# A change to a kernel

A Trainium2 kernel in Tile. Each change is traced through the code before it is run; then its result is given, and at the end why.

## The inputs

From the reference program:

~~~python
D_MODEL = 1024
BATCH = 1
SEQ = 512
DEPTH = 1
DEC_BATCH = 1
DEC_SEQ = 32
PAST_LEN = 256
CHUNK = 64
HEAD_DIM = 64
A_HEADS = D_MODEL // HEAD_DIM
A_KV_HEADS = A_HEADS // 4
A_GROUP = A_HEADS // A_KV_HEADS
A_WINDOW = 128
A_PREV = A_WINDOW // CHUNK
B_HEADS = D_MODEL // HEAD_DIM
B_PREV = 8
B_REACH = B_PREV * CHUNK
REL_CLIP = 128
N_REL = 2 * REL_CLIP + 1
D_FF = 2816
CONV_W = 3
EPS = 1e-6
NEG_INF = -1e30
A_Q = A_HEADS * HEAD_DIM
A_KV = A_KV_HEADS * HEAD_DIM
B_W = B_HEADS * HEAD_DIM
N_IN = A_Q + 2 * A_KV + 3 * B_W + 2 * D_MODEL
SPLITS = (A_Q, A_Q + A_KV, A_Q + 2 * A_KV, A_Q + 2 * A_KV + B_W,
          A_Q + 2 * A_KV + 2 * B_W, A_Q + 2 * A_KV + 3 * B_W,
          A_Q + 2 * A_KV + 3 * B_W + D_MODEL)
kernel_name = 'hybrid_swa_sink_chunkband_convffn_step'
_drawn_inputs = setup_inputs
def setup_inputs(seed: int = 0) -> dict:
    key = jax.random.key(seed)
    ks = jax.random.split(key, 22)
    nrm = lambda k, shape, scale: scale * jax.random.normal(k, shape, jnp.float32)
    wa, wb = min(A_WINDOW, PAST_LEN), min(B_REACH, PAST_LEN)
    return {
        'x_prompt': nrm(ks[0], (BATCH, SEQ, D_MODEL), 1.0),
        'x_sample': nrm(ks[1], (DEC_BATCH, DEC_SEQ, D_MODEL), 1.0),
        'cache_a_k': nrm(ks[2], (DEPTH, DEC_BATCH, wa, A_KV_HEADS, HEAD_DIM), 1.0),
        'cache_a_v': nrm(ks[3], (DEPTH, DEC_BATCH, wa, A_KV_HEADS, HEAD_DIM), 1.0),
        'cache_b_k': nrm(ks[4], (DEPTH, DEC_BATCH, wb, B_HEADS, HEAD_DIM), 1.0),
        'cache_b_v': nrm(ks[5], (DEPTH, DEC_BATCH, wb, B_HEADS, HEAD_DIM), 1.0),
        'cache_ffn_conv': nrm(ks[6], (DEPTH, DEC_BATCH, CONV_W - 1, 2 * D_FF), 1.0),
        'norm1_g': 1.0 + nrm(ks[7], (DEPTH, D_MODEL), 0.02),
        'w_in': nrm(ks[8], (DEPTH, D_MODEL, N_IN), D_MODEL ** -0.5),
        'b_gate': nrm(ks[9], (DEPTH, 2 * D_MODEL), 0.02),
        'qn_a_g': 1.0 + nrm(ks[10], (DEPTH, HEAD_DIM), 0.02),
        'kn_a_g': 1.0 + nrm(ks[11], (DEPTH, HEAD_DIM), 0.02),
        'qn_b_g': 1.0 + nrm(ks[12], (DEPTH, HEAD_DIM), 0.02),
        'kn_b_g': 1.0 + nrm(ks[13], (DEPTH, HEAD_DIM), 0.02),
        'sinks_a': nrm(ks[14], (DEPTH, A_HEADS), 0.5),
        'rel_bias_b': nrm(ks[15], (DEPTH, N_REL, B_HEADS), 0.1),
        'w_out': nrm(ks[16], (DEPTH, D_MODEL, D_MODEL), D_MODEL ** -0.5),
        'norm2_g': 1.0 + nrm(ks[17], (DEPTH, D_MODEL), 0.02),
        'w_up': nrm(ks[18], (DEPTH, D_MODEL, 2 * D_FF), D_MODEL ** -0.5),
        'conv_w': nrm(ks[19], (DEPTH, CONV_W, 2 * D_FF), CONV_W ** -0.5),
        'conv_b': nrm(ks[20], (DEPTH, 2 * D_FF), 0.02),
        'w_down': nrm(ks[21], (DEPTH, D_FF, D_MODEL), D_FF ** -0.5),
    }
def setup_inputs(seed=0):
    import zlib
    import numpy as np
    out = dict(_drawn_inputs(seed))
    spreads = {}
    factors = {'norm1_g': 2.822,
     'b_gate': 8.0,
     'qn_a_g': 8.0,
     'kn_a_g': 2.754,
     'qn_b_g': 8.0,
     'kn_b_g': 2.8,
     'sinks_a': 34.472,
     'rel_bias_b': 8.0,
     'norm2_g': 2.814,
     'conv_b': 3.672,
     'cache_a_v': 7.834}
    for name, (base, spread) in spreads.items():
        noise = np.random.default_rng([zlib.crc32(name.encode()), seed]).standard_normal(out[name].shape)
        drawn = base * np.exp(spread * noise) if base else spread * noise
        out[name] = __import__('jax').numpy.asarray(drawn.astype(out[name].dtype))
    for name, factor in factors.items():
        out[name] = (out[name] * factor).astype(out[name].dtype)
    return out
~~~

## The kernel

This version passes the check below. Parts that the changes do not touch are left out, as marked.

~~~python
import heapq
from contextlib import ExitStack, nullcontext
import numpy as np
import concourse.bass as bass
import concourse.tile as tile
from concourse import mybir
F32 = mybir.dt.float32
F32R = mybir.dt.float32r
AF = mybir.ActivationFunctionType
ALU = mybir.AluOpType
PSUM = bass.MemoryType.PSUM
D = 1024
NP = 512
NS = 32
T = NP + NS
HALVES = ((0, 272), (272, 272))
KC = D // 128
HEADS = 16
KV = 4
CA = 128
CB = 256
FF = 2816
UT = 2 * FF // 128
GT = FF // 128
PAIRS = 8
REST = GT - 2 * PAIRS
EARLY = 5
UNITS = PAIRS // 2
H = T // 2
EPS = 1e-6
NEG = -1e30
A_BLK = 80
B_BLK = 96
LN_EXP = "natural_log_exp_and_others"
QA, KA, VA, QB, KB, VB, GA, GB = 0, 8, 10, 12, 20, 28, 36, 44
_names = (("n2", 8), ("bg", 16), ("qk", 4), ("sink", 16), ("sink_s", 4),
          ("cw0", UT), ("cw1", UT), ("cw2", UT), ("cb", UT), ("cc", 2 * UT))
COL, _o = {}, 0
for _n, _w in _names:
    COL[_n] = (_o, _o + _w)
    _o += _w
NCOLS = _o
A_T = [(0, 0, 128, 128)] + [(128 + 256 * (t - 1), 128 * (t - 1), 256, 0) for t in range(1, 4)]
B_OFF = [0, 128, 384, 768]
LAT_FIRST, LAT_ROW = 9.15, 0.35
LAT_SQ, LAT_NORM, LAT_DMA = 2.9, 6.89, 3.63
LAT_Z, LAT_SOFT, LAT_PT = 6.55, 9.34, 4.75
LAT_SOFT_S, LAT_PTS = 8.46, 1.1
PACE_A, PACE_B, PACE_S = 7.09, 5.87, 1.44
WARM = 7
START = "x0a w0 x0b x1 w1 x2 w0 x3 w1 x4 x5 x6 x7"
FIRST = 3
RESCALE = 8
GATES_B = (1, 2, 12, 12)
SOONER = 300
LATER = -300
class Stream:
    def __init__(self, nc):
        self.nc = nc
        self.clock, self.seq, self.next = 0.0, 0, 0.0
        self.tasks, self.heads = [], []
        self.live = {}
    def matmul(self, out, lhsT, rhs, **kw):
        n = 1
        for d in rhs.shape[1:]:
            n *= d
        self.clock += max(n / 2350, 0.108)
        return self.nc.tensor.matmul(out, lhsT=lhsT, rhs=rhs, **kw)
    def transpose(self, out, src, ident):
        self.clock += 0.109
        return self.nc.tensor.transpose(out, src, ident)
    def run(self, gen):
        for wait in gen:
            heapq.heappush(self.tasks, (self.clock + wait, self.seq, gen))
            self.seq += 1
            break
    def queue(self, fetch, start, needs, pace, ahead=0):
        self.heads.insert(len(self.heads) - ahead, [fetch, start, needs, None, pace])
        self.prefetch()
    def reserve(self, name, n, limit):
        while self.live.get(name, 0) + n > limit:
            self.idle()
        self.live[name] = self.live.get(name, 0) + n
    def release(self, name, n):
        self.live[name] -= n
    def prefetch(self):
        for h in self.heads[:2]:
            if h[0] is not None:
                h[3] = h[0]()
                h[0] = None
    def ready(self, now):
        if not self.heads or self.clock < self.next:
            return False
        return all(n and n[0] <= now for n in self.heads[0][2])
    def step(self):
        if self.tasks and self.tasks[0][0] <= self.clock:
            self.run(heapq.heappop(self.tasks)[2])
        elif self.ready(self.clock):
            _, start, _, loaded, pace = self.heads.pop(0)
            self.next = self.clock + pace
            self.run(start(loaded))
            self.prefetch()
    def idle(self):
        before = len(self.tasks), len(self.heads), self.seq
        self.step()
        if before == (len(self.tasks), len(self.heads), self.seq):
            self.clock += 0.1
    def flush(self):
        while self.tasks or self.heads:
            self.idle()
def body(ctx, tc, a, o):
    nc = tc.nc
    pe = Stream(nc)
    mm, transpose = pe.matmul, pe.transpose
    act = nc.scalar.activation
    V, G = nc.vector, nc.gpsimd
    rr = lambda t: t.bitcast(F32)
    const = ctx.enter_context(tc.tile_pool(name="const", bufs=1))
    wp = ctx.enter_context(tc.tile_pool(name="wp", bufs=2))
    xp = ctx.enter_context(tc.tile_pool(name="xp", bufs=1))
    psd = ctx.enter_context(tc.tile_pool(name="psd", bufs=3, space=PSUM))
    psa = ctx.enter_context(tc.tile_pool(name="psa", bufs=5, space=PSUM))
    n1 = const.tile([128, 8], F32, name="n1")
    nc.scalar.preload_act_table_set(LN_EXP)
    def bank(pool):
        return pool.tile([128, 512], F32, name="ps")
    loads = {}
    def load(out, src, kind="x"):
        with tc.issue_after(loads[kind].ins) if kind in loads else nullcontext():
            loads[kind] = nc.sync.dma_start(out=out, in_=src)
    plan = []
    for u in range(13):
        for g in range(4):
            if GATES_B[g] == u:
                plan += [GB + 2 * g, GB + 2 * g + 1]
        if u < 4:
            if u % 2 == 0:
                plan += [KA + u // 2, VA + u // 2]
            plan += [QA + 2 * u, QA + 2 * u + 1, GA + 2 * u, GA + 2 * u + 1]
        elif u < 12:
            plan += [QB + u - 4, KB + u - 4, VB + u - 4]
    sources = [a["w_in"][m] for m in plan] + [a["w_out"][m] for m in range(8)]
    ffn = len(sources)
    gate_order = list(range(2 * PAIRS, GT)) + [j + e * PAIRS for j in range(PAIRS) for e in range(2)]
    for i in gate_order:
        sources += [a["w_up"][i], a["w_up"][GT + i]]
    sources += [a["w_down"][m] for m in range(KC * REST // 8)]
    W = {}
    state = {"prepped": 0, "used": 0}
    def prep(n):
        raw = wp.tile([128, 1024], F32, name="w_raw", bufs=2)
        hi = wp.tile([128, 1024], F32R, name="w_hi")
        lo = wp.tile([128, 1024], F32R, name="w_lo")
        W[n] = (hi, lo)
        cuts = (0, 256, 1024) if n < 2 else (0, 1024)
        for c in map(slice, cuts, cuts[1:]):
            load(raw[:, c], sources[n][:, c])
            if n < ffn:
                G.tensor_scalar(hi[:, c], raw[:, c], 1.0, 1.0, ALU.mult, ALU.mult)
            else:
                nc.scalar.copy(hi[:, c], raw[:, c])
            V.tensor_tensor(lo[:, c], raw[:, c], rr(hi)[:, c], ALU.subtract)
            yield
    def prep_next():
        with tc.high_priority(LATER):
            for _ in prep(state["prepped"]):
                pass
        state["prepped"] += 1
    def weights():
        n = state["used"]
        state["used"] += 1
        while state["prepped"] < min(n + 3, len(sources)):
            prep_next()
        return W.pop(n)
    def triple(ps, w, k, c0, cn, first, last):
        ks = slice(128 * k, 128 * k + 128)
        xs, xl = (x[:, c0:c0 + cn] for x in moving[k])
        mm(ps[:, :cn], lhsT=w[0][:, ks], rhs=xs, start=first, stop=False)
        mm(ps[:, :cn], lhsT=w[0][:, ks], rhs=xl, start=False, stop=False)
        mm(ps[:, :cn], lhsT=w[1][:, ks], rhs=xs, start=False, stop=last)
    assert FIRST + 2 <= RESCALE
    moving = [None] * KC
    early, norm_done, scaled = [], [], []
    def dense(evac, pool=None):
        if not norm_done:
            return dense_first(evac)
        if early:
            pool = psa
            early.clear()
        w = weights()
        for s, (c0, cn) in enumerate(HALVES):
            ps = bank(pool or psd)
            for k in range(KC):
                triple(ps, w, k, c0, cn, k == 0, k == KC - 1)
                if k == KC - 1:
                    evac(s, c0, cn, ps[:, :cn])
                if xt:
                    rescale(state["used"], s, k)
                pe.step()
    def rescale(n, s, k):
        if n == RESCALE - 1 and k % 2 == 0:
            j = 4 * s + k // 2
            with tc.issue_after(state["left"].ins):
                V.tensor_tensor(xt[j], xt[j], rstd, ALU.mult)
        half = HALVES[0] if (n, s) == (RESCALE, 1) else HALVES[1] if (n, s) == (RESCALE + 1, 0) else None
        if half:
            c = slice(half[0], half[0] + half[1])
            row_split(k, xt[k][:, c], "n1", *(t[:, c] for t in moving[k]))
            if k == KC - 1:
                scaled.append(n)
                if n > RESCALE:
                    xt.clear()
    def interleaved(halves, ks):
        for k in ks:
            for ps, w, s in halves:
                triple(ps, w, k, *HALVES[s], k == 0, k == KC - 1)
                pe.step()
# ... lines 218 to 227 left out
        for i, (ps, _, s) in enumerate(halves):
            c0, cn = HALVES[s]
            early[i // 2][0](s, c0, cn, ps[:, :cn])
    def leave(z, ps, c0, cn):
        if not scaled:
            state["left"] = V.tensor_tensor(z, ps, rstd[:, c0:c0 + cn], ALU.mult)
            return state["left"]
        return nc.scalar.copy(z, ps)
    cols = const.tile([128, NCOLS], F32, name="cols")
    def col(name, i):
        return n1[:, i:i + 1] if name == "n1" else cols[:, COL[name][0] + i:COL[name][0] + i + 1]
    ident = const.tile([128, 128], F32, name="ident")
    ones = const.tile([128, 128], F32R, name="ones")
    V.memset(rr(ones), 1.0 / D)
    bdiag = const.tile([128, 128], F32R, name="bdiag")
# ... lines 243 to 245 left out
    eps = const.tile([128, 1], F32, name="eps")
    V.memset(eps, EPS)
    gains = const.tile([128, 4], F32, name="gains")
    qk0 = COL["qk"][0]
    def newton(st, cn, pool):
        y = pool.tile([128, 272], F32, name="t_y")[:, :cn]
        act(y, st, AF.Ln, bias=eps)
        act(y, y, AF.Exp, scale=-0.5)
        b = pool.tile([128, 272], F32, name="t_b")[:, :cn]
        act(b, y, AF.Square)
        V.scalar_tensor_tensor(b, st, eps, b, ALU.add, ALU.mult)
        return b, y
    def row_split(k, x, gname, h=None, l=None):
        if h is None:
            h = xp.tile([128, T], F32R, name=f"xh{k}")
            l = xp.tile([128, T], F32R, name=f"xl{k}")
        act(h, x, AF.Identity, scale=col(gname, k))
        V.scalar_tensor_tensor(l, x, col(gname, k), rr(h), ALU.mult, ALU.subtract)
        return h, l
    class RowNorm:
        def __init__(self, slots, tmp):
            self.slots, self.tmp, self.n, self.sums = slots, tmp, 0, []
            self.r = xp.tile([128, T], F32, name="rstd")
        def row(self, x, e):
            q = self.slots.tile([128, T], F32, name="s")
# ... lines 271 to 282 left out
        def finish(self):
            yield LAT_FIRST if xt else LAT_ROW
            with tc.high_priority(SOONER):
                for c0, cn in HALVES:
                    st = bank(psa)[:, :cn]
                    mm(st, lhsT=rr(ones), rhs=self.sum[:, c0:c0 + cn], start=True, stop=True)
                    rs = self.r[:, c0:c0 + cn]
                    b, y = newton(st, cn, self.tmp)
                    V.scalar_tensor_tensor(rs, b, -3.0, y, ALU.add, ALU.mult)
                    V.tensor_scalar(rs, rs, -0.5, 1.0, ALU.mult, ALU.mult)
            norm_done.append(True)
    mix = ctx.enter_context(ExitStack())
    sp = mix.enter_context(tc.tile_pool(name="sp", bufs=19, side="right"))
    att = ctx.enter_context(ExitStack())
    ap = att.enter_context(tc.tile_pool(name="ap", bufs=2))
    slot = lambda dt=F32: sp.tile([128, T], dt, name="s")
# ... lines 299 to 301 left out
        mm(warm, lhsT=zeros[:, :128], rhs=zeros[:, :512], start=i == 0, stop=i == WARM - 1)
# ... lines 303 to 305 left out
    for step in START.split():
# ... lines 307 to 309 left out
        else:
            c = {"": slice(0, T), "a": slice(0, HALVES[0][1]), "b": slice(HALVES[0][1], T)}[step[2:]]
            load(xt[n][:, c], a["x"][n][:, c])
            if c.start == 0:
                moving[n] = [xp.tile([128, T], F32R, name=f"x{p}{n}") for p in "hl"]
# ... lines 315 to 326 left out
    def head_norm(gi, write):
        def task(s, c0, cn, ps):
            z = ap.tile([128, 272], F32, name="z", bufs=4)[:, :cn]
            sq = ap.tile([128, 272], F32, name="t_sq", bufs=2)[:, :cn]
            sqh = ap.tile([128, 272], F32R, name="t_sqh")[:, :cn]
            sql = ap.tile([128, 272], F32R, name="t_sql")[:, :cn]
# ... lines 333 to 345 left out
            zn = ap.tile([128, 272], F32, name="zn")[:, :cn]
# ... lines 347 to 349 left out
        def evac(s, c0, cn, ps):
            pe.run(task(s, c0, cn, ps))
        return evac
    def split(dst_hi, dst_lo, src, e=V):
        nc.scalar.copy(dst_hi, src)
        e.tensor_tensor(dst_lo, src, rr(dst_hi), ALU.subtract)
    def dup(t, own, other):
        nc.sync.dma_start(out=rr(t)[other], in_=rr(t)[own])
    def pair_rows():
        return ((0, slice(0, 64), slice(64, 128)), (1, slice(64, 128), slice(0, 64)))
    def load_q(stacks, sample, ready):
        def write(s, c0, cn, zn):
            n = min(cn, NP - c0)
            for hh, own, other in pair_rows():
                q = stacks[hh]
                nc.scalar.copy(q[own, c0:c0 + n], zn[own, :n])
                V.tensor_tensor(q[other, c0:c0 + n], zn[own, :n], rr(q)[own, c0:c0 + n], ALU.subtract)
            if s == 1:
                sample(zn[:, NP - c0:NP - c0 + NS])
                ready.append(pe.clock + LAT_NORM)
        return write
# ... lines 371 to 386 left out
        def evac(s, c0, cn, ps):
            leave(z[:, c0:c0 + cn], ps, c0, cn)
            if s == 1:
                pe.run(task())
        return evac
    def softmax(p, tiles, mx, sinkcol):
        n = len(tiles)
        nm = ap.tile([128, 4], F32, name="nm", bufs=3)[:, :n]
        V.tensor_scalar(nm, mx, -1.0, 1.0, ALU.mult, ALU.mult)
        sm = ap.tile([128, 4], F32, name="sm", bufs=4)[:, :n]
        for t, sl in enumerate(tiles):
            act(p[:, sl], p[:, sl], AF.Exp, bias=nm[:, t:t + 1], accum_out=sm[:, t:t + 1])
        if sinkcol is not None:
            es = ap.tile([128, 4], F32, name="es", bufs=3)[:, :n]
            act(es, nm, AF.Exp, bias=sinkcol)
            V.tensor_tensor(sm, sm, es, ALU.add)
        rc = ap.tile([128, 4], F32, name="rc", bufs=3)[:, :n]
        V.reciprocal(rc, sm)
        for t, sl in enumerate(tiles):
            G.tensor_scalar(p[:, sl], p[:, sl], rc[:, t:t + 1], 1.0, ALU.mult, ALU.mult)
    def scores(out, lhs, rhs, bias, floor, mx):
        ps = bank(psa)
        n = len(lhs)
        for i in range(n):
            mm(ps[:, :rhs[i].shape[1]], lhsT=lhs[i], rhs=rhs[i], start=i == 0, stop=i == n - 1)
        ps = ps[:, :out.shape[1]]
        V.tensor_tensor_reduce(out=out, in0=ps, in1=bias, op0=ALU.add, op1=ALU.max, scale=1.0,
                               scalar=floor, accum_out=mx)
    def transposed(p, blocks, n):
        ps = bank(psa)
        for src, dst in blocks:
            transpose(ps[:, dst:dst + 128], p[:, src:src + 128], ident)
        h = ap.tile([128, 512], F32R, name="pt_h", bufs=3)
        l = ap.tile([128, 512], F32R, name="pt_l", bufs=3)
        nc.scalar.copy(h[:, :n], ps[:, :n])
        V.tensor_tensor(l[:, :n], ps[:, :n], rr(h)[:, :n], ALU.subtract)
        return h, l
    def fold(po, dst, hh, n):
        own, other = ((slice(0, 64), slice(64, 128)), (slice(64, 128), slice(0, 64)))[hh]
        t = ap.tile([128, 512], F32, name="t_o", bufs=2)
        nc.scalar.copy(t[own, :n], po[other])
        V.tensor_tensor(dst[own], po[own], t[own, :n], ALU.add)
    def fetch(name, i, cols, src):
        t = ap.tile([128, cols], F32, name=name)
        v = t[:, :src.shape[1]]
        load(v, src, "bias")
        return v
    def attend_prompt(q, kh, kl, bias, floor, sinkcol, geo, groups, vt, hh, dst, dh, scored, done):
        p = ap.tile([128, 1280], F32, name="p")
        mx = ap.tile([128, 4], F32, name="mx", bufs=4)
        tiles = []
        for t, (pc, k0, n, bc) in enumerate(geo):
# ... lines 439 to 447 left out
        for blocks, n, _ in groups:
# ... lines 449 to 453 left out
        for (h, l), (_, _, prods) in zip(pts, groups):
# ... lines 455 to 462 left out
    def attend_sample(lhs, rhs, bias, floor, sinkcol, nb, rows, pv, dst, scored, done):
        n = nb * rows
        p = ap.tile([128, 288], F32, name="p_s", bufs=1)[:, :n]
        mx = ap.tile([128, 1], F32, name="mx_s")
# ... lines 467 to 471 left out
        ps = bank(psa)[:rows, :nb * 128]
        for b in range(nb):
            transpose(ps[:, 128 * b:128 * b + 128], p[:, rows * b:rows * b + rows], ident)
        pt = ap.tile([128, 3, 128], F32, name="pts", bufs=2)[:rows, :nb]
# ... lines 476 to 496 left out
    def after(x, y):
        tc.add_manual_dep(x.ins, y.ins.name,
                          mybir.DependencyInfo(mybir.DependencyClass.Sync, mybir.DependencyReason.DATA),
                          reason="batch")
    def gates(base, ids, done):
        zs, evs = [], []
        for i in ids:
            z = slot()
            def evac(s, c0, cn, ps, z=z):
                evs.append(leave(z[:, c0:c0 + cn], ps, c0, cn))
# ... lines 507 to 516 left out
    class Join:
        def __init__(self, n, fn):
            self.n, self.fn, self.zs = n, fn, None
        def gate(self, zs):
            self.zs = zs
            self.one()
        def one(self):
            self.n -= 1
            if self.n == 0:
                self.fn(self.zs)
    def load_ka(t):
        pe.reserve("k", 4, 8)
        pe.reserve("ks", 2, 2)
        kh = [ap.tile([128, NP], F32R, name="k", bufs=8) for _ in range(2)]
        kl = [ap.tile([128, NP], F32R, name="k", bufs=8) for _ in range(2)]
        sh = [ap.tile([128, 288], F32R, name="ks_hi")[:, :NS + CA] for _ in range(2)]
        sl = [ap.tile([128, 288], F32R, name="ks_lo")[:, :NS + CA] for _ in range(2)]
        raw = ap.tile([128, CB], F32, name="c_k", bufs=1)[:, :CA]
# ... lines 535 to 553 left out
    def load_va(t):
        pe.reserve("v", 2, 4)
        pe.reserve("vs", 2, 6)
        vt = ap.tile([128, 4, 2, 2, 64], F32R, name="v")
        vs = ap.tile([128, 3, 128], F32, name="v_s", bufs=3)[:A_BLK, :2]
        ready = []
        dense(load_v(vt, vs, a["ca_v"][t], o["va"][t], NP - CA, ready))
        return vt, vs, ready
    joins = [Join(4, None) for _ in range(KC)]
    def gates_b(g):
        def done(zs):
            for u in range(2):
                joins[2 * g + u].gate(zs[u])
        gates(8, (2 * g, 2 * g + 1), done)
    def gates_at(u):
        for g in range(4):
            if GATES_B[g] == u:
                gates_b(g)
    def group_a(j, ka, va):
        half = j % 2
        kh, kl, vt, vs = ka[0][half], ka[1][half], va[0], va[1]
        qsam = ap.tile([128, 4, NS], F32R, name="q_sa")
        oa = [slot() for _ in range(2)]
        def join(gz):
            for u in range(2):
                G.tensor_tensor(gz[u], gz[u], oa[u], ALU.mult)
                gate_part[2 * j + u] = gz[u]
        both = Join(6, join)
# ... lines 582 to 584 left out
        def scored():
            pe.release("q", 1)
            kuse.one()
        def finished():
            vuse.one()
            both.one()
        def finished_s():
            pe.release("vs", 1)
            both.one()
        for u in range(2):
            pe.reserve("q", 2, 5)
            st2 = [ap.tile([128, NP], F32R, name="q", bufs=5) for _ in range(2)]
            ready = []
            qready.append(ready)
            def sample(zn, u=u):
                for hh, own, other in pair_rows():
                    h = 2 * u + hh
                    nc.scalar.copy(qsam[own, h], zn[own])
                    V.tensor_tensor(qsam[other, h], zn[own], rr(qsam)[own, h], ALU.subtract)
            for hh in range(2):
                h = 4 * j + 2 * u + hh
                def start(bias, u=u, hh=hh, st2=st2, h=h):
                    sc = col("sink", h)
                    return attend_prompt(st2[hh], kh, kl, bias, sc, sc, a_geo, a_groups, vt, half,
                                         oa[u], hh, scored, finished)
                pe.queue(lambda h=h: fetch("bias", h, 512, a["alibi"][h]), start, (ready, ka[2], va[2]), PACE_A)
            dense(head_norm(0, load_q(st2, sample, ready)))
        def pv(po, pt):
            for hh, own, _ in pair_rows():
                for b in range(2):
                    mm(po[own], lhsT=vs[:, b, 64 * half:64 * half + 64],
                       rhs=pt[:, b].rearrange("p (u h q) -> p u h q", u=2, h=2)[:, :, hh, :],
                       start=b == 0, stop=b == 1, skip_group_check=True)
# ... lines 618 to 630 left out
    qs_hi = [const.tile([128, 128], F32R, name=f"qs_hi{i}") for i in range(4)]
    qs_lo = [const.tile([128, 128], F32R, name=f"qs_lo{i}") for i in range(4)]
    for x in qs_hi + qs_lo:
        V.memset(rr(x), 0.0)
    def pair_b(i, ob, one):
# ... lines 636 to 638 left out
        st2 = [ap.tile([128, NP], F32R, name="q", bufs=5) for _ in range(2)]
        qr, kr, vr = [], [], []
        def sample(zn):
            for hh, own, _ in pair_rows():
                c = 64 * (i % 2) + 32 * hh
                split(qs_hi[u][own, c:c + NS], qs_lo[u][own, c:c + NS], zn[own])
# ... lines 645 to 647 left out
        kh = [ap.tile([128, NP], F32R, name="k", bufs=8) for _ in range(2)]
        kl = [ap.tile([128, NP], F32R, name="k", bufs=8) for _ in range(2)]
        ks_hi = ap.tile([128, 288], F32R, name="ks_hi")
        ks_lo = ap.tile([128, 288], F32R, name="ks_lo")
        raw = ap.tile([128, CB], F32, name="c_k", bufs=1)
# ... lines 653 to 669 left out
        vt = ap.tile([128, 4, 2, 2, 64], F32R, name="v")
        vs = ap.tile([128, 3, 128], F32, name="v_s", bufs=3)[:B_BLK]
        def scored():
            pe.release("q", 1)
            pe.release("k", 2)
        def finished():
            pe.release("v", 1)
            one()
        for hh in range(2):
            def start(bias, hh=hh):
                return attend_prompt(st2[hh], kh[hh], kl[hh], bias, -3.0e38, None, b_geo, b_groups, vt, hh,
                                     ob, hh, scored, finished)
# ... lines 682 to 684 left out
    def group_b(g):
        obs = [slot(), slot()]
        def join(i, u):
            def run(z):
                (G if i < 6 else V).tensor_tensor(z, z, obs[u], ALU.mult)
                V.tensor_tensor(z, z, gate_part[i], ALU.add)
                h, l = slot(F32R), slot(F32R)
                split(h, l, z)
                mixed[i] = (h, l)
            return run
        for u in range(2):
            joins[2 * g + u].fn = join(2 * g + u, u)
        def scored_s():
            pe.release("ks", 2)
            pe.release("qs", 2)
        def finished_s():
            pe.release("vs", 4)
            for u in range(2):
                joins[2 * g + u].one()
        pairs = []
# ... lines 705 to 708 left out
        def pv(po, pt):
            for u in range(2):
                for hh, own, _ in pair_rows():
                    h = 2 * u + hh
                    for b in range(3):
                        mm(po[own, u], lhsT=pairs[u][0][:, b, own], rhs=pt[:, b, NS * h:NS * h + NS],
                           start=b == 0, stop=b == 2, skip_group_check=True)
        lhs, rhs = [], []
        for u in range(2):
            v = (2 * g + u) % 4
            lhs += [qs_hi[v], qs_hi[v], qs_lo[v]]
            rhs += [pairs[u][1], pairs[u][2], pairs[u][1]]
        pe.queue(lambda: fetch("bias_s", g, 288, a["rel_s"][g]),
                 lambda bias: attend_sample(lhs, rhs, bias, -3.0e38, None, 3, B_BLK, pv,
                                            obs, scored_s, finished_s),
                 pairs[1][3], PACE_S, 2)
    for g in range(4):
        group_b(g)
    gates_at(12)
    lag = 2
    w0, w1 = weights(), weights()
    halves = [(bank(psd), w0, 0), (bank(psd), w0, 1), (bank(psd), w1, 0), (bank(psa), w1, 1)]
    for k in range(KC):
        while mixed[k] is None:
            pe.idle()
        moving[k] = mixed[k]
        interleaved(halves[:2], (k,))
        if k >= lag:
# ... lines 737 to 741 left out
    fp = att.enter_context(tc.tile_pool(name="fp", bufs=50, reuse_waits="tile"))
    ft = att.enter_context(tc.tile_pool(name="ft", bufs=1, reuse_waits="tile"))
    x1 = [fp.tile([128, T], F32, name="s") for _ in range(KC)]
    for m in range(KC):
        load(x1[m], a["x"][m])
    norm = RowNorm(fp, ft)
    rstd2 = norm.r
    rows = [None] * KC
    def residual(m):
        def evac(s, c0, cn, ps):
            xs = x1[m][:, c0:c0 + cn]
            V.tensor_tensor(xs, ps, xs, ALU.add)
            if s == 1:
                rows[m] = row_split(m, x1[m], "n2")
                norm.row(x1[m], lambda k, n: V)
        return evac
    for i, (ps, _, s) in enumerate(halves):
        c0, cn = HALVES[s]
        residual(i // 2)(s, c0, cn, ps[:, :cn])
    for m in range(2, KC):
        dense(residual(m))
    moving[:] = rows
    norm_done.clear()
    mix.close()
    gp = mix.enter_context(tc.tile_pool(name="gp", bufs=19, side="right", reuse_waits="tile"))
    us = [ft.tile([128, T + 2], F32, name=f"u{i}") for i in range(2)]
    for u in us:
        V.memset(u[:, 0:2], 0.0)
    state_u = ft.tile([128, UT, 4], F32, name="state_u")
    gated = []
    carry = ft.tile([128, UT, 2], F32, name="carry")
    per = lambda name: cols[:, slice(*COL[name])]
    state_c = per("cc").rearrange("p (m r) -> p m r", r=2)
    t = ft.tile([128, UT], F32, name="t_c")
    late_g = lambda *x: tc.keep_in_program_order(G.tensor_tensor(*x))
    for r in range(2):
        late_g(carry[:, :, r], per("cw0"), state_c[:, :, r], ALU.mult)
        late_g(carry[:, :, r], carry[:, :, r], per("cb"), ALU.add)
    late_g(t, per("cw1"), state_c[:, :, 1], ALU.mult)
    late_g(carry[:, :, 0], carry[:, :, 0], t, ALU.add)
    def conv(m, n, done):
        u = us[n % 2]
        def evac(s, c0, cn, ps):
            V.tensor_tensor(u[:, 2 + c0:2 + c0 + cn], ps, rstd2[:, c0:c0 + cn], ALU.mult)
            if s == 0:
                return
            G.tensor_scalar(state_u[:, m, 0:2], u[:, NP:NP + 2], 1.0, 1.0, ALU.mult, ALU.mult)
            G.tensor_scalar(state_u[:, m, 2:4], u[:, T:T + 2], 1.0, 1.0, ALU.mult, ALU.mult)
            c = fp.tile([128, T], F32, name="s")
            act(c, u[:, 0:T], AF.Identity, scale=col("cw0", m), bias=col("cb", m))
            V.scalar_tensor_tensor(c, u[:, 1:T + 1], col("cw1", m), c, ALU.mult, ALU.add)
            G.tensor_scalar(c[:, NP:NP + 1], carry[:, m, 0:1], 1.0, 1.0, ALU.mult, ALU.mult)
            G.tensor_scalar(c[:, NP + 1:NP + 2], u[:, NP + 2:NP + 3], col("cw1", m), carry[:, m, 1:2],
                            ALU.mult, ALU.add)
            V.scalar_tensor_tensor(c, u[:, 2:T + 2], col("cw2", m), c, ALU.mult, ALU.add)
            done(c)
        dense(evac, psa if n % 2 else psd)
    rest, pairs = [], []
    homes = [gp] * 19 + [fp] * (7 * EARLY + 2 * REST - 19) + [f"x{p}{k}" for k in range(KC) for p in "hl"]
    def home():
        h = homes.pop(0) if homes else fp
        return xp.tile([128, T], F32R, name=h) if isinstance(h, str) else h.tile([128, T], F32R, name="s")
    def make_pair(v1, v2):
        b11, b12, b21, b22 = (v[:, c:c + H] for v in (v1, v2) for c in (0, H))
        t13, t24 = (fp.tile([128, T], F32, name="s") for _ in range(2))
        first, *wide = home(), (home(), home()), (home(), home()), (home(), home())
        nc.scalar.copy(first[:, :H], b11)
        V.tensor_tensor(first[:, H:], b11, rr(first)[:, :H], ALU.subtract)
        split(*wide[0], v2)
        V.tensor_tensor(t13[:, :H], b11, b12, ALU.subtract)
        V.tensor_tensor(t13[:, H:], b12, b22, ALU.subtract)
        split(*wide[1], t13)
        V.tensor_tensor(t24[:, :H], b22, t13[:, :H], ALU.add)
        V.tensor_tensor(t24[:, H:], b21, t24[:, :H], ALU.subtract)
        split(*wide[2], t24)
        ops = {"b11": (first[:, :H], first[:, H:])}
        for names, hl in zip((("b21", "b22"), ("t1", "t3"), ("t2", "t4")), wide):
            for e, name in enumerate(names):
                ops[name] = tuple(x[:, e * H:e * H + H] for x in hl)
        pairs.append(ops)
    late = []
    for n, i in enumerate(gate_order):
        part = []
        def value(c, part=part):
            act(c, c, AF.Gelu)
            part.append(c)
        def gate(c, part=part, n=n):
            v = part[0]
            V.tensor_tensor(v, v, c, ALU.mult)
            if n < REST:
                h, l = home(), home()
                split(h, l, v)
                rest.append((h, l))
                return
            late.append(v)
            if n % 2 and len(pairs) < EARLY:
                make_pair(*late)
                late.clear()
        conv(i, 2 * n, value)
        conv(GT + i, 2 * n + 1, gate)
    nc.sync.dma_start(out=o["conv"], in_=state_u)
    for j in range(0, len(late), 2):
        make_pair(late[j], late[j + 1])
    def sums():
        for n in range(KC // 2 * UNITS):
            raw = wp.tile([128, 1024], F32, name="w_raw", bufs=2)
            load(raw, a["w_pair"][n])
            wc, wd, wa, wb = (raw[:, 256 * e:256 * e + 256] for e in range(4))
            s13, s24 = (fp.tile([128, 2, 256], F32, name="s") for _ in range(2))
            s1, s3, s2, s4 = s13[:, 0], s13[:, 1], s24[:, 0], s24[:, 1]
            V.tensor_tensor(s13, raw[:, 256:768].rearrange("p (e c) -> p e c", e=2),
                            wc.unsqueeze(1).to_broadcast([128, 2, 256]), ALU.add)
            V.tensor_tensor(s2, s1, wa, ALU.add)
            V.tensor_tensor(s4, s2, wb, ALU.add)
            for x in (wa, s2, s3, s1, wb, wd, s4):
                w = fp.tile([128, 2, 256], F32R, name="s")
                nc.scalar.copy(w[:, 0], x)
                V.tensor_tensor(w[:, 1], x, rr(w)[:, 0], ALU.subtract)
                ready.append(w)
                yield
    ready = []
    making = sums()
    def operand(n, ahead=10):
        while len(ready) <= n + ahead:
            with tc.high_priority(LATER):
                if next(making, 0) == 0:
                    break
        return ready[n]
    held = {}
    def block(n):
        if n // 8 not in held:
            held[n // 8] = weights()
        hi, lo = held[n // 8]
        ks = slice(128 * (n % 8), 128 * (n % 8) + 128)
        return hi[:, ks], lo[:, ks]
    for m in range(KC):
        ps = [bank(psa if m % 2 else psd) for _ in HALVES]
        for k in range(REST):
            for s, (c0, cn) in enumerate(HALVES):
                hi, lo = block(m * REST + k)
                gh, gl = (x[:, c0:c0 + cn] for x in rest[k])
                mm(ps[s][:, :cn], lhsT=hi, rhs=gh, start=k == 0, stop=False)
                mm(ps[s][:, :cn], lhsT=hi, rhs=gl, start=False, stop=False)
                mm(ps[s][:, :cn], lhsT=lo, rhs=gh, start=False, stop=k == REST - 1)
        for s, (c0, cn) in enumerate(HALVES):
            V.tensor_tensor(x1[m][:, c0:c0 + cn], ps[s][:, :cn], x1[m][:, c0:c0 + cn], ALU.add)
        if m == KC - 2:
            operand(0)
    FACTORS = ("b11", "t2", "t3", "t1", "b21", "t4", "b22")
    nbank, nprod = 0, 0
    for m in range(0, KC, 2):
        (y11, y12), (y21, y22) = ((x[:, :H], x[:, H:]) for x in x1[m:m + 2])
        ps = []
        for _ in FACTORS:
            ps.append(bank(psd if nbank % 8 < 3 else psa)[:, :H])
            nbank += 1
        p1 = ft.tile([128, 272], F32, name="t_y")
        v2 = ft.tile([128, 272], F32, name="t_b")
        v3 = ft.tile([128, 272], F32, name="t_v")
        def leave(e):
            add, sub = ALU.add, ALU.subtract
            tt = V.tensor_tensor
            if e == 0:
                nc.scalar.copy(p1, ps[0])
                G.tensor_tensor(y11, y11, p1, add)
            elif e == 1:
                tt(v2, ps[1], p1, sub)
                tt(y12, y12, v2, sub)
            elif e == 2:
                tt(v3, ps[2], v2, add)
                tt(y22, y22, v3, add)
                G.tensor_tensor(y21, y21, v3, add)
            elif e == 3:
                tt(y22, y22, ps[3], sub)
                tt(y12, ps[3], y12, add)
                store(1, 1)
            else:
                y, r, h = ((y11, 0, 0), (y21, 1, 0), (y12, 0, 1))[e - 4]
                tt(y, ps[e], y, add)
                store(r, h)
        def store(r, h):
            nc.sync.dma_start(out=o["y"][m + r, :, h * H:h * H + H], in_=x1[m + r][:, h * H:h * H + H])
        for u in range(UNITS):
            for e, name in enumerate(FACTORS):
                w = operand(nprod)
                nprod += 1
                for j in range(2):
                    xh, xl = pairs[2 * u + j][name]
                    ks = slice(128 * j, 128 * j + 128)
                    first, last = (u, j) == (0, 0), (u, j) == (UNITS - 1, 1)
                    mm(ps[e], lhsT=w[:, 0, ks], rhs=xh, start=first, stop=False)
                    mm(ps[e], lhsT=w[:, 0, ks], rhs=xl, start=False, stop=False)
                    mm(ps[e], lhsT=w[:, 1, ks], rhs=xh, start=False, stop=last)
                if u == UNITS - 1:
                    leave(e)
def _tiles(w):
    k, m = w.shape
    return np.ascontiguousarray(
        w.reshape(k // 128, 128, m // 128, 128).transpose(2, 1, 0, 3).reshape(m // 128, 128, k))
def _layout(i):
    f = {n: np.asarray(v) for n, v in i.items()}
    r = {}
    x = np.zeros((T, D), np.float32)
    x[:NP] = f["x_prompt"][0]
    x[NP:] = f["x_sample"][0]
    r["x"] = np.ascontiguousarray(x.T).reshape(KC, 128, T)
    r["w_in"] = _tiles(f["w_in"][0])
    r["w_out"] = _tiles(f["w_out"][0])
    r["w_up"] = _tiles(f["w_up"][0])
    wd = _tiles(f["w_down"][0]).reshape(KC, 128, GT, 128)
    tail = wd[:, :, 2 * PAIRS:].transpose(0, 2, 1, 3)
    r["w_down"] = np.ascontiguousarray(
        tail.reshape(KC * REST // 8, 8, 128, 128).transpose(0, 2, 1, 3).reshape(-1, 128, 1024))
    pair = wd[:, :, :2 * PAIRS].reshape(KC // 2, 2, 128, 2, UNITS, 2, 128)
    r["w_pair"] = np.ascontiguousarray(
        pair[:, ::-1].transpose(0, 4, 2, 1, 3, 5, 6).reshape(KC // 2 * UNITS, 128, 1024))
    c = np.zeros((128, NCOLS), np.float32)
    def put(name, v):
        c[:, COL[name][0]:COL[name][1]] = v
    r["n1"] = np.ascontiguousarray(f["norm1_g"][0].reshape(8, 128).T)
    put("n2", f["norm2_g"][0].reshape(8, 128).T)
    put("bg", f["b_gate"][0].reshape(16, 128).T)
    for n, name in enumerate(("qn_a_g", "qn_b_g", "kn_a_g", "kn_b_g")):
        c[0:64, COL["qk"][0] + n] = f[name][0]
        c[64:128, COL["qk"][0] + n] = f[name][0]
# ... lines 967 to 970 left out
    for t in range(3):
        put(f"cw{t}", f["conv_w"][0, t].reshape(UT, 128).T)
    put("cb", f["conv_b"][0].reshape(UT, 128).T)
    put("cc", f["cache_ffn_conv"][0, 0].reshape(2, UT, 128).transpose(2, 1, 0).reshape(128, 2 * UT))
    r["cols"] = c
    r["ident"] = np.eye(128, dtype=np.float32)
    r["ca_k"] = np.ascontiguousarray(f["cache_a_k"][0, 0].reshape(CA, 2, 128).transpose(1, 2, 0))
    r["cb_k"] = np.ascontiguousarray(f["cache_b_k"][0, 0].reshape(CB, 8, 128).transpose(1, 2, 0))
    va = np.zeros((2 * A_BLK, 256), np.float32)
    va[NS:] = f["cache_a_v"][0, 0].reshape(CA, 256)
    r["ca_v"] = np.ascontiguousarray(va.reshape(2, A_BLK, 2, 128).transpose(2, 1, 0, 3))
    vb = np.zeros((3 * B_BLK, 1024), np.float32)
    vb[NS:] = f["cache_b_v"][0, 0].reshape(CB, 1024)
    r["cb_v"] = np.ascontiguousarray(vb.reshape(3, B_BLK, 8, 128).transpose(2, 1, 0, 3))
    slopes = np.float32(2.0) ** (np.float32(-8.0) * np.arange(1, HEADS + 1, dtype=np.float32) / np.float32(HEADS))
    q = np.arange(128)[:, None]
# ... lines 987 to 993 left out
    als = -slopes[:, None, None] * np.abs(dist).astype(np.float32)[None]
    r["alibi_s"] = np.ascontiguousarray(als.reshape(KV, 128, CA + NS)).astype(np.float32)
    table = f["rel_bias_b"][0]
    k = np.arange(512)[None, :]
    idx = np.clip(q + 384 - k, -128, 128) + 128
    rel = np.ascontiguousarray(table[idx].transpose(2, 0, 1))
    rel[:, (q < 64) & (k >= 448)] = NEG
    r["rel"] = rel
    pos_b = np.concatenate([np.arange(CB, CB + NS), np.arange(CB)])
    idx = np.clip(np.arange(NS)[:, None] + CB - pos_b[None, :], -128, 128) + 128
    r["rel_s"] = np.ascontiguousarray(table[idx].transpose(2, 0, 1)).reshape(4, 128, CB + NS)
    return r
_OUTS = {"y": (KC, 128, T), "ka": (2, 128, CA + NS), "va": (2, 128, CA + NS),
         "kb": (8, 128, T), "vb": (8, 128, T), "conv": (128, UT, 4)}
def kernel(**inputs):
    import concourse.bacc as bacc
    from concourse.bass_utils import run_bass_kernel_spmd
    nc = bacc.Bacc("TRN2", target_bir_lowering=False, num_devices=1, dynamic_dma_scratch_size=1024)
    arrays, a, o = {}, {}, {}
    for name, v in _layout(inputs).items():
        arrays[f"in_{name}"] = v
        a[name] = nc.dram_tensor(f"in_{name}", v.shape, mybir.dt.from_np(v.dtype), kind="ExternalInput").ap()
    for name, shape in _OUTS.items():
        o[name] = nc.dram_tensor(f"out_{name}", shape, F32, kind="ExternalOutput").ap()
# ... lines 1018 to 1021 left out
    def tokens(t, c0, c1, shape):
        return np.ascontiguousarray(t[:, :, c0:c1].transpose(2, 0, 1)).reshape(shape)
    conv = out["conv"].transpose(2, 1, 0).reshape(4, 2 * FF)
# ... lines 1025 to 1039 left out
~~~

## The check

Each version is built for the chip and then run in the instruction-level simulator with its race detector on. The run must end, and the outputs must be finite and agree with the reference within bounds. A version can fail by a data race, a semaphore race, a deadlock, NaN or inf, wrong values, a read of memory that it has not written, or a refusal by the build. The simulator fills memory that was never written with NaN and refuses most reads of bytes that still belong to an earlier tile. Tile gives a tile its slot at its first write; tiles of one tag take their slots in the order in which the code first writes them, while other ready work may be reordered; a deadlock over slots is found when the kernel is built.

## Change 1, to the kernel above

~~~diff
--- before.py
+++ after.py
@@ -24,9 +24,13 @@
 GT = FF // 128
 PAIRS = 8
 REST = GT - 2 * PAIRS
-EARLY = 5
 UNITS = PAIRS // 2
 H = T // 2
+SHARED = (7, 9, 11, 13, 15, 17)
+AHEAD_UP = 6
+TAKE = {17: 6, 18: 1, 19: 1, 20: 1, 21: 1}
+HOMES = lambda g, f: [f] * 3 + [g] * 7 + [f] * 7 + [g] * 6 + [f] * 8 + [g] * 4 + [f] * 3 + [g] * 2
+RESCALE2 = 6
 EPS = 1e-6
 NEG = -1e30
 A_BLK = 80
@@ -142,8 +146,9 @@
     sources = [a["w_in"][m] for m in plan] + [a["w_out"][m] for m in range(8)]
     ffn = len(sources)
     gate_order = list(range(2 * PAIRS, GT)) + [j + e * PAIRS for j in range(PAIRS) for e in range(2)]
-    for i in gate_order:
-        sources += [a["w_up"][i], a["w_up"][GT + i]]
+    for n, i in enumerate(gate_order):
+        if n not in SHARED:
+            sources += [a["w_up"][i], a["w_up"][GT + i]]
     sources += [a["w_down"][m] for m in range(KC * REST // 8)]
     W = {}
     state = {"prepped": 0, "used": 0}
@@ -779,25 +784,123 @@
         late_g(carry[:, :, r], carry[:, :, r], per("cb"), ALU.add)
     late_g(t, per("cw1"), state_c[:, :, 1], ALU.mult)
     late_g(carry[:, :, 0], carry[:, :, 0], t, ALU.add)
-    def conv(m, n, done):
+    def conv_end(m, u, done, own):
+        G.tensor_scalar(state_u[:, m, 0:2], u[:, NP:NP + 2], 1.0, 1.0, ALU.mult, ALU.mult)
+        G.tensor_scalar(state_u[:, m, 2:4], u[:, T:T + 2], 1.0, 1.0, ALU.mult, ALU.mult)
+        c = own.tile([128, T], F32, name="s")
+        act(c, u[:, 0:T], AF.Identity, scale=col("cw0", m), bias=col("cb", m))
+        V.scalar_tensor_tensor(c, u[:, 1:T + 1], col("cw1", m), c, ALU.mult, ALU.add)
+        G.tensor_scalar(c[:, NP:NP + 1], carry[:, m, 0:1], 1.0, 1.0, ALU.mult, ALU.mult)
+        G.tensor_scalar(c[:, NP + 1:NP + 2], u[:, NP + 2:NP + 3], col("cw1", m), carry[:, m, 1:2],
+                        ALU.mult, ALU.add)
+        V.scalar_tensor_tensor(c, u[:, 2:T + 2], col("cw2", m), c, ALU.mult, ALU.add)
+        done(c)
+    def conv(m, n, done, own):
         u = us[n % 2]
         def evac(s, c0, cn, ps):
-            V.tensor_tensor(u[:, 2 + c0:2 + c0 + cn], ps, rstd2[:, c0:c0 + cn], ALU.mult)
-            if s == 0:
-                return
-            G.tensor_scalar(state_u[:, m, 0:2], u[:, NP:NP + 2], 1.0, 1.0, ALU.mult, ALU.mult)
-            G.tensor_scalar(state_u[:, m, 2:4], u[:, T:T + 2], 1.0, 1.0, ALU.mult, ALU.mult)
-            c = fp.tile([128, T], F32, name="s")
-            act(c, u[:, 0:T], AF.Identity, scale=col("cw0", m), bias=col("cb", m))
-            V.scalar_tensor_tensor(c, u[:, 1:T + 1], col("cw1", m), c, ALU.mult, ALU.add)
-            G.tensor_scalar(c[:, NP:NP + 1], carry[:, m, 0:1], 1.0, 1.0, ALU.mult, ALU.mult)
-            G.tensor_scalar(c[:, NP + 1:NP + 2], u[:, NP + 2:NP + 3], col("cw1", m), carry[:, m, 1:2],
-                            ALU.mult, ALU.add)
-            V.scalar_tensor_tensor(c, u[:, 2:T + 2], col("cw2", m), c, ALU.mult, ALU.add)
-            done(c)
+            if n < RESCALE2:
+                V.tensor_tensor(u[:, 2 + c0:2 + c0 + cn], ps, rstd2[:, c0:c0 + cn], ALU.mult)
+            else:
+                nc.scalar.copy(u[:, 2 + c0:2 + c0 + cn], ps)
+            if s == 1:
+                conv_end(m, u, done, own)
         dense(evac, psa if n % 2 else psd)
+    scaled_x, plain, forms = [], [], []
+    def with_norm(k):
+        x = fp.tile([128, T], F32, name="s")
+        V.scalar_tensor_tensor(x, x1[k], col("n2", k), rstd2, ALU.mult, ALU.mult)
+        h, l = (fp.tile([128, T], F32R, name="s") for _ in range(2))
+        split(h, l, x)
+        scaled_x.append(x)
+        plain.append((h, l))
+    def sums_of(v1, v2, t13, t24):
+        b11, b12, b21, b22 = (v[:, c:c + H] for v in (v1, v2) for c in (0, H))
+        V.tensor_tensor(t13[:, :H], b11, b12, ALU.subtract)
+        V.tensor_tensor(t13[:, H:], b12, b22, ALU.subtract)
+        V.tensor_tensor(t24[:, :H], b22, t13[:, :H], ALU.add)
+        V.tensor_tensor(t24[:, H:], b21, t24[:, :H], ALU.subtract)
+    def form(j):
+        t13, t24 = (fp.tile([128, T], F32, name="s") for _ in range(2))
+        sums_of(scaled_x[2 * j], scaled_x[2 * j + 1], t13, t24)
+        ops = {}
+        for e, (names, t) in enumerate(((("t1", "t3"), t13), (("t2", "t4"), t24))):
+            h, l = (xp.tile([128, T], F32R, name=f"x{p}{2 * j + e}") for p in "hl")
+            split(h, l, t)
+            for i, name in enumerate(names):
+                ops[name] = tuple(x[:, i * H:i * H + H] for x in (h, l))
+        for e, names in enumerate((("b11", "b12"), ("b21", "b22"))):
+            for i, name in enumerate(names):
+                ops[name] = tuple(x[:, i * H:i * H + H] for x in plain[2 * j + e])
+        forms.append(ops)
+    def sums_up():
+        for n in range(len(SHARED)):
+            wc, wd, wa, wb = (fp.tile([128, T], F32, name="s")[:, :512] for _ in range(4))
+            for e, w in enumerate((wc, wd, wa, wb)):
+                load(w, a["w_shared"][n, :, 512 * e:512 * e + 512])
+            s1, s2, s3, s4 = (fp.tile([128, T], F32, name="s")[:, :512] for _ in range(4))
+            def both(x):
+                h, l = (fp.tile([128, T], F32R, name="s")[:, :512] for _ in range(2))
+                split(h, l, x)
+                ready_up.append((h, l))
+            both(wa)
+            yield
+            V.tensor_tensor(s1, wc, wd, ALU.add)
+            V.tensor_tensor(s2, s1, wa, ALU.add)
+            both(s2)
+            yield
+            both(s1)
+            yield
+            V.tensor_tensor(s3, wc, wa, ALU.add)
+            both(s3)
+            yield
+            both(wb)
+            yield
+            V.tensor_tensor(s4, s2, wb, ALU.add)
+            both(s4)
+            yield
+            both(wd)
+            yield
+    ready_up, used_up = [], []
+    making_up = sums_up()
+    def ahead_up(n):
+        while len(ready_up) < len(used_up) + n:
+            with tc.high_priority(LATER):
+                if next(making_up, 0) == 0:
+                    break
+    def shared(m1, m2, nth, done1, done2, own):
+        pool = psa if nth % 2 else psd
+        ba, bb, bc = (bank(pool)[:, :H] for _ in range(3))
+        p0, q1, e = (ft.tile([128, 272], F32, name=x) for x in ("t_y", "t_b", "t_v"))
+        (y11, y12), (y21, y22) = ((u[:, 2:2 + H], u[:, 2 + H:2 + T]) for u in us)
+        tt = V.tensor_tensor
+        def product(ps, name, first):
+            ahead_up(AHEAD_UP)
+            h, l = ready_up[len(used_up)]
+            used_up.append(name)
+            for j in range(KC // 2):
+                ks = slice(128 * j, 128 * j + 128)
+                xh, xl = forms[j][name]
+                mm(ps, lhsT=h[:, ks], rhs=xh, start=first and j == 0, stop=False, skip_group_check=True)
+                mm(ps, lhsT=h[:, ks], rhs=xl, start=False, stop=False, skip_group_check=True)
+                mm(ps, lhsT=l[:, ks], rhs=xh, start=False, stop=j == KC // 2 - 1, skip_group_check=True)
+        product(bb, "b11", True)
+        nc.scalar.copy(p0, bb)
+        product(ba, "t2", True)
+        nc.scalar.copy(q1, ba)
+        product(bb, "t1", False)
+        nc.scalar.copy(e, bb)
+        product(ba, "t3", False)
+        tt(y22, ba, e, ALU.subtract)
+        product(bc, "b21", True)
+        tt(y11, bc, p0, ALU.add)
+        product(bb, "b22", False)
+        tt(y12, bb, q1, ALU.subtract)
+        conv_end(m1, us[0], done1, own)
+        product(ba, "t4", False)
+        tt(y21, ba, p0, ALU.subtract)
+        conv_end(m2, us[1], done2, fp)
     rest, pairs = [], []
-    homes = [gp] * 19 + [fp] * (7 * EARLY + 2 * REST - 19) + [f"x{p}{k}" for k in range(KC) for p in "hl"]
+    homes = [f"x{p}{k}" for k in range(KC) for p in "hl"] + HOMES(gp, fp)
     def home():
         h = homes.pop(0) if homes else fp
         return xp.tile([128, T], F32R, name=h) if isinstance(h, str) else h.tile([128, T], F32R, name="s")
@@ -808,40 +911,60 @@
         nc.scalar.copy(first[:, :H], b11)
         V.tensor_tensor(first[:, H:], b11, rr(first)[:, :H], ALU.subtract)
         split(*wide[0], v2)
-        V.tensor_tensor(t13[:, :H], b11, b12, ALU.subtract)
-        V.tensor_tensor(t13[:, H:], b12, b22, ALU.subtract)
+        sums_of(v1, v2, t13, t24)
         split(*wide[1], t13)
-        V.tensor_tensor(t24[:, :H], b22, t13[:, :H], ALU.add)
-        V.tensor_tensor(t24[:, H:], b21, t24[:, :H], ALU.subtract)
         split(*wide[2], t24)
         ops = {"b11": (first[:, :H], first[:, H:])}
         for names, hl in zip((("b21", "b22"), ("t1", "t3"), ("t2", "t4")), wide):
             for e, name in enumerate(names):
                 ops[name] = tuple(x[:, e * H:e * H + H] for x in hl)
         pairs.append(ops)
-    late = []
+    gated, made = [], [0]
+    def take(n):
+        for _ in range(n):
+            j = made[0]
+            if j < REST:
+                if j >= len(gated):
+                    return
+                h, l = home(), home()
+                split(h, l, gated[j])
+                rest.append((h, l))
+            else:
+                j = REST + 2 * (j - REST)
+                if j + 1 >= len(gated):
+                    return
+                make_pair(gated[j], gated[j + 1])
+            made[0] += 1
+    tile_no = 0
     for n, i in enumerate(gate_order):
         part = []
+        own = gp if n <= max(SHARED) else fp
         def value(c, part=part):
             act(c, c, AF.Gelu)
             part.append(c)
-        def gate(c, part=part, n=n):
+        def gate(c, part=part):
             v = part[0]
             V.tensor_tensor(v, v, c, ALU.mult)
-            if n < REST:
-                h, l = home(), home()
-                split(h, l, v)
-                rest.append((h, l))
-                return
-            late.append(v)
-            if n % 2 and len(pairs) < EARLY:
-                make_pair(*late)
-                late.clear()
-        conv(i, 2 * n, value)
-        conv(GT + i, 2 * n + 1, gate)
+            gated.append(v)
+        if n in SHARED:
+            shared(i, GT + i, SHARED.index(n), value, gate, own)
+        else:
+            for e, (m, done) in enumerate(((i, value), (GT + i, gate))):
+                conv(m, tile_no, done, own if e == 0 else fp)
+                if 1 <= tile_no <= 4:
+                    with_norm(2 * tile_no - 2)
+                    with_norm(2 * tile_no - 1)
+                if tile_no == RESCALE2 - 1:
+                    moving[:] = plain
+                if RESCALE2 <= tile_no < RESCALE2 + 4:
+                    form(tile_no - RESCALE2)
+                if tile_no >= RESCALE2 + 4 and len(used_up) < 7 * len(SHARED):
+                    ahead_up(AHEAD_UP)
+                tile_no += 1
+        if n >= max(SHARED):
+            take(TAKE.get(n, 1))
     nc.sync.dma_start(out=o["conv"], in_=state_u)
-    for j in range(0, len(late), 2):
-        make_pair(late[j], late[j + 1])
+    take(GT)
     def sums():
         for n in range(KC // 2 * UNITS):
             raw = wp.tile([128, 1024], F32, name="w_raw", bufs=2)
@@ -948,6 +1071,10 @@
     r["w_in"] = _tiles(f["w_in"][0])
     r["w_out"] = _tiles(f["w_out"][0])
     r["w_up"] = _tiles(f["w_up"][0])
+    up = r["w_up"].reshape(2, GT, 128, KC // 2, 2, 128)
+    order = list(range(2 * PAIRS, GT)) + [j + e * PAIRS for j in range(PAIRS) for e in range(2)]
+    r["w_shared"] = np.ascontiguousarray(
+        up[::-1][:, [order[n] for n in SHARED]].transpose(1, 2, 0, 4, 3, 5).reshape(len(SHARED), 128, 2048))
     wd = _tiles(f["w_down"][0]).reshape(KC, 128, GT, 128)
     tail = wd[:, :, 2 * PAIRS:].transpose(0, 2, 1, 3)
     r["w_down"] = np.ascontiguousarray(
~~~

### Trace

1. The hunks, in order.
- Constants: `EARLY` goes; `SHARED`, `AHEAD_UP`, `TAKE`, `HOMES`, `RESCALE2` arrive.
- `sources`: six entries of `gate_order` lose their two `w_up` blocks.
- `conv` is cut into `conv` and `conv_end`. From tile 6 on it evacuates by `nc.scalar.copy`, and the result tile comes from `own`.
- New `with_norm`, `sums_of`, `form`, `sums_up`, `ahead_up`, `shared`: `fp` tag "s", `xp` tags xh0 to xl7, `ft` tags t_y, t_b, t_v, and three PSUM banks.
- `homes` is reordered, `make_pair` calls `sums_of`, `take` replaces `late`, and the main loop counts `tile_no`.
- `_layout` adds `w_shared`.

2. Sources. 22 entries minus 6 leaves 16, so 32 up blocks are followed by KC*REST/8 = 6 down blocks. `conv` runs for the same 16 entries and calls `dense` twice each. Thus `state["used"]` reaches `w_down` exactly when `block(0)` asks for it. No remaining line names `EARLY`.

3. Layout of `w_shared`. `w_up` is [44,128,1024], viewed as (value/gate, GT, p, j, parity, 128). After `up[::-1]` and the transpose, one row holds gate-even, gate-odd, value-even, value-odd, 512 columns each. `sums_up` loads them as wc, wd, wa, wb. Inside each, columns 128*j belong to k = 2j + parity, which is the `ks` of `product`. `kernel` declares a DRAM input for every key of `_layout`, so the name exists. This closes.

4. Does the seven-product algebra hold? t1 = b11-b12, t3 = b12-b22, t2 = b22+t1, t4 = b21-t2. s1 = wc+wd, s2 = s1+wa, s3 = wc+wa, s4 = s2+wb.
- y22 = s2t2 + s3t3 - wa·b11 - s1t1. Coefficients: wa gives b22+b11-b12+b12-b22-b11 = 0; wc gives t2+t3-t1 = b12; wd gives t2-t1 = b22. Right.
- y12 = wa·b11 + s1t1 + s4b22 - s2t2: wa gives b11+b22-t2 = b12; wb gives b22; wc and wd give t1+b22-t2 = 0. Right.
- y21 = s2t2 + s3t3 + wd·t4 - wa·b11: wa gives 0, wc gives t2+t3 = b11, wd gives t2+t4 = b21. Right.
- y11 = wb·b21 + wa·b11. Right.
The `both` order wa, s2, s1, s3, wb, s4, wd matches b11, t2, t1, t3, b21, b22, t4. This closes.

5. Is reading a bank mid-sum and adding to it later sound? `product(bb, "t1", False)` uses start False after `copy(p0, bb)`. The Trainium skill's PSUM page says that a matmul without `first_mm` adds where the bit is set, that engine reads and writes leave bits alone, and that a synchronised read of a partial sum is allowed. ba, bb and bc are separate bank tiles, so no `first_mm` clears another's bits. Each bank sees one start=True, on j == 0 only. The read-then-matmul order is a tracked dependency of the same tile. Every `tt` has one PSUM input. Three banks fit both psd (3) and psa (5).

6. Normalised operands. `with_norm` runs at tiles 1 to 4 for k 0,1 through 6,7, so `plain` has 8 entries before `moving[:] = plain` at tile 5. Tiles 0 to 5 are multiplied by `rstd2`; tile 6 and later use plain operands and a plain copy. The switch agrees on both sides: n < 6 against `tile_no == RESCALE2 - 1`. `x1` already holds the residual rows and `cols` holds n2.

7. Is `rstd2` written before `with_norm(0)` reads it? `finish` writes it as a task, and `norm_done.clear()` sends tile 0 to `dense_first`. The printed tail, `early[i // 2][0](s, c0, cn, ps[:, :cn])`, shows that evacuations of several tiles run in one call, so tile 0 is deferred. If the deferral lasts until `FIRST` = 3 tiles here too, nothing advances `pe.clock` before the read at tile 1, and `rstd2` would be read unwritten. If it lasts two tiles in this second phase, where `finish` waits only `LAT_ROW` = 0.35 (about one triple), the write comes first. The body of `dense_first` is left out. This stays open and proves no fault.

8. `xp` tiles. `form(0)` to `form(3)` run after tiles 6 to 9 and retake xh0 to xl7, last read by tile 5. Indices 2j+e cover 0 to 7. The first `shared` is n = 7, after tiles 0 to 13, so four forms exist. `homes` reuses those names first at n = 17, in `take(6)` after the last `shared` has issued its reads. This closes.

9. `gp`, 19 slots. For n = 0 to 17 the value tile takes a slot, giving 18. `take(6)` at n = 17 moves 0 to 5 into 12 `xp` homes, leaving 12. Pair 0 frees 6 and 7 and uses 4 `xp` homes plus 3 fp. Pair 1 takes 7 gp beside gated 8 to 17: 17. Pair 3 takes 6 beside gated 12 to 17 and 7 homes: 19. Pair 5 takes 4: 2 + 13 + 4 = 19. Pair 6 takes 2: 17 + 2 = 19. It never exceeds 19, and each release is issued before the next request.

10. `fp`, 50 slots, during the shared blocks. x1 holds 8 and plain 16; scaled_x (8) is gone after form(3). `ahead_up(6)` counts the current product, so ready pairs are 6, or 12 tiles. Raw blocks take at most 4 and s1 to s4 at most 4. That is 44, plus a gate result or two: 46. Before the forms finish: 8 + 24 + 2 + 1 = 35. Tile 10 starts the look-ahead only after the forms.

11. `fp` in the pair phase. `moving` is still plain for n = 18 to 21, so 24 stay. At n = 21: 24 + 4 gated + 11 homes + 2 temporaries = 41. Afterwards plain is free; the last pair has 8 + 33 homes + 2 gated + 2 temporaries = 45. 33 is also the old total (28 + 5). Then `sums` asks for up to 11 w plus s13 and s24, past 50. These are the last first-writes of the tag, and each w is freed by a product needing only earlier w, so they drain.

12. Does `take` end properly? Takes are 6, 1, 1, 1, 1, then up to 22: rest 6, pairs 8, and at j = 22 the test `j + 1 >= len(gated)` returns. Pairing of gated[6+2q] with the next keeps e = 0 and e = 1 of one j, as the old `n % 2` test did.

13. Neighbours. us[0] and us[1] are written as [2:274] and [274:546], all 544 columns, with the two zero columns untouched. `ft` tiles t_y, t_b and t_v are 272 wide and bufs=1; the next block's `p0` waits on y21's read. `load` chains `w_shared` on the SP queue; its slots free on earlier-issued work, so no cycle with `w_raw` shows. `next(making_up, 0) == 0` stops only at exhaustion. Closures take `part`, `done` and `own` as arguments, so deferred evacuations keep their own.

14. Weighing. Algebra, layouts, slots and banks all close. The riskiest new access is the `with_norm` read of `rstd2` at tile 1; no printed line closes it, and only a three-tile deferral would break it, as an unwritten read. The tight gp count of 19 closes at `HOMES`. The forecast is a pass, with that reservation.

Verdict before the run: it passes the check (chance of passing: 69 in 100).

### Result

The version passed the check. It also gave the right result on a Trainium2 chip.

## Why change 1 passed

A near version deadlocked:

~~~text
DeadlockException: Deadlock detected!
Tile s_11388 (needed by I-11400, InstTensorTensor from kernel.py::360) is waiting for a slot of tag 's' (without tag= or offset=, a tile's tag is its name) of pool 'gp' (bufs=19); all of that tag's slots are held by s_10530, s_10708, s_11052, s_11053, s_11054, s_11055, s_11056, s_11057, s_11058, s_11362, s_11363, s_11364, s_11365, s_11366, s_11367, s_11384, s_11385, s_11386, s_11387.
Tile w_raw_11900 (needed by I-11901, InstDMACopy from kernel.py::134) is waiting for a slot of tag 'w_raw' (without tag= or offset=, a tile's tag is its name) of pool 'wp' (bufs=2); all of that tag's slots are held by w_raw_11770, w_raw_11798.
[cut]
~~~

From that version to this one:

~~~diff
--- before.py
+++ after.py
@@ -28,7 +28,7 @@
 H = T // 2
 SHARED = (7, 9, 11, 13, 15, 17)
-AHEAD_UP = 4
+AHEAD_UP = 6
 TAKE = {17: 6, 18: 1, 19: 1, 20: 1, 21: 1}
-HOMES = lambda g, f: [f] * 3 + [g] * 7 + [f] * 7 + [g] * 6 + [f] * 1 + [g] * 6
+HOMES = lambda g, f: [f] * 3 + [g] * 7 + [f] * 7 + [g] * 6 + [f] * 8 + [g] * 4 + [f] * 3 + [g] * 2
 RESCALE2 = 6
 EPS = 1e-6
~~~

The tightest place is tag "s" of pool `gp`, with 19 slots. It holds gated values made with `own = gp if n <= max(SHARED) else fp`, and the operands that `home()` puts there. Operands live until the final products, so they cannot make way.

After 16 `xp` homes (12 for `rest`, 4 for pair 0), `HOMES` gives pair 1 seven `gp` slots, pair 3 six, pair 4 none, pair 5 four, pair 6 two. Counted with a pair's own `gp` sources as still held, the peaks are at most 17 at pair 1, then 6 + 7 + 6 = 19 at pair 3, 2 + 13 + 4 = 19 at pair 5, and 17 + 2 = 19 at pair 6.

The near version's list ended `[f] * 1 + [g] * 6`, so pair 4 also drew six from `gp`. Even once its own two sources are freed, 2 + 13 + 6 = 21 are needed. The message shows that state: 19 holders that group as 2, 7, 6 and 4, and `s_11388` waits for a fifth operand. The two older tiles are likely gated 16 and 17, which only pair 5, later in the code, consumes. The `w_raw` wait is likely downstream of this.

`[f] * 8` removes pair 4's demand. `AHEAD_UP` changed in the same step; the message does not implicate it, and a run with that value alone was not run. The rule, that a tile waits for a slot of its tag, is in the message.

The trace in hindsight. The forecast was right. Step 9 decided it: its counts 18, 12, 17, 19, 19 and 19 recount correctly with a pair's own `gp` sources counted as still held, and it covers the list the near version got wrong, though it passes over pair 4 without saying that this pair takes nothing from `gp`. The other counts, including 44, 41, 45 and 33 for `fp`, recount too. Step 7 rested on `dense_first`, whose body is left out; the pass settles in the simulator that `rstd2` is written before `with_norm(0)` reads it, and the correct chip result agrees. Step 11's claim that requests past 50 slots drain is settled by the build.

To carry over. When long-lived operands and their still-unconsumed source values share one pool tag, recount the held slots at each maker in code order, counting the sources that only a later maker frees, and check every peak against `bufs`.
